# A change to a kernel

A Trainium2 kernel in raw Bass. Each change is traced through the code before it is run; then its result is given, and at the end why.

## The inputs

From the reference program:

~~~python
D_MODEL = 1024
BATCH = 1
SEQ = 512
DEPTH = 2
MLA_HEADS = 8
MLA_NOPE = 64
MLA_ROPE = 32
MLA_V = 64
MLA_Q_RANK = 256
MLA_KV_RANK = 128
ROPE_BASE = 10000.0
Q_BLOCK = 128
POS_MAX_OFFSET = 4096
MLSTM_HEADS = 4
MLSTM_DH = 64
MLSTM_CHUNK = 64
M_INIT = -1e30
SSD_HEADS = 4
SSD_HEADDIM = 64
SSD_GROUPS = 2
SSD_HPG = SSD_HEADS // SSD_GROUPS
SSD_STATE = 128
SSD_CONV = 5
SSD_CHUNK = 128
MLA_OUT = MLA_HEADS * MLA_V
MLSTM_W = MLSTM_HEADS * MLSTM_DH
SSD_INNER = SSD_HEADS * SSD_HEADDIM
MIX_WIDTH = MLA_OUT + MLSTM_W + SSD_INNER
SSD_CONV_DIM = SSD_INNER + 2 * SSD_GROUPS * SSD_STATE
IN_SIZES = (MLA_Q_RANK, MLA_KV_RANK, MLA_ROPE,
            MLSTM_W, MLSTM_W, MLSTM_W, MLSTM_W, 4 * MLSTM_HEADS,
            SSD_INNER, SSD_CONV_DIM, 2 * SSD_HEADS)
IN_WIDTH = sum(IN_SIZES)
N_GROUPS = 4
EXPERTS_PER_GROUP = 4
N_EXPERTS = N_GROUPS * EXPERTS_PER_GROUP
TOP_K = 2
D_EXPERT = 256
DEEPNORM_ALPHA = (2 * DEPTH) ** 0.25
DEEPNORM_BETA = (8 * DEPTH) ** -0.25
def setup_inputs(seed=0):
    out = dict(first_inputs(seed))
    for name, value in second_inputs(seed + 1).items():
        if name != "x":
            out[name + "_2"] = value
    return out
def setup_inputs(seed=0):
    import zlib
    import numpy as np
    out = dict(_drawn_inputs(seed))
    spreads = {}
    factors = {'mla_q_norm': 8.0,
     'mla_kv_norm': 8.0,
     'mlstm_norm': 8.0,
     'ssd_conv_b': 5.749,
     'ssd_d': 8.0,
     'ssd_norm': 6.686,
     'router_group_b': 7.279,
     'router_expert_b': 8.0,
     'norm_mix_w_2': 3.586,
     'gdn_norm_w_2': 17.921,
     'lru_conv_b_2': 8.977,
     'lru_gate_a_b_2': 198.424,
     'lru_gate_x_b_2': 53.082,
     'norm_mlp_w_2': 11.393,
     'final_norm_w_2': 22.054}
    for name, (base, spread) in spreads.items():
        noise = np.random.default_rng([zlib.crc32(name.encode()), seed]).standard_normal(out[name].shape)
        drawn = base * np.exp(spread * noise) if base else spread * noise
        out[name] = __import__('jax').numpy.asarray(drawn.astype(out[name].dtype))
    for name, factor in factors.items():
        out[name] = (out[name] * factor).astype(out[name].dtype)
    return out
~~~

## The kernel

This version passes the check below. Parts that the changes do not touch are left out, as marked.

~~~python
import math
from contextlib import ExitStack, contextmanager
import numpy as np
import concourse.bass as bass
from concourse import mybir
F32 = mybir.dt.float32
F32R = mybir.dt.float32r
I32 = mybir.dt.int32
ALU = mybir.AluOpType
ACT = mybir.ActivationFunctionType
AX = mybir.AxisListType
P = 128
S = 512
NT = S // P
# ... lines 15 to 20 left out
HEADS, NOPE, ROPE, VD = 8, 64, 32, 64
# ... lines 22 to 25 left out
C_QN, C_KVN, C_CW, C_CB, C_DS, C_SN, C_SGN, C_SB, C_AL, C_IB, C_MN, C_LG, C_LB, C_L2G, C_L2B, C_N = 0, 2, 3, 33, 39, 41, 43, 44, 45, 46, 47, 49, 57, 65, 73, 81
# ... lines 27 to 29 left out
TERMS = ((0, 0), (0, 1), (1, 0))
# ... lines 31 to 38 left out
def stage(nc, name, *names):
    with ExitStack() as ctx:
        sems = [ctx.enter_context(nc.semaphore(n, num=FIRST_SEM + i)) for i, n in enumerate(names)]
# ... lines 42 to 113 left out
def transpose_stage(nc, m, XS=None, loads=None, params=None):
    with stage(nc, "transpose_stage", "transposed", "xt_act", "xt_dve", "param_in") as (block, (transposed, xt_act, xt_dve, param_in)):
# ... lines 116 to 132 left out
        def _(act):
            chunks = range(KD) if XS else range(0, KD, 2)
            for k in chunks:
                act.wait_ge(transposed, k + 1)
                act.copy(XS[:, 0, k, :] if XS else m.XT[:, k, :], m.ps[k][:, :]).then_inc(xt_act, 1)
            act.wait_ge(xt_act, len(chunks))
        @block.vector
        def _(dve):
            if XS:
                for k in range(KD):
                    dve.wait_ge(xt_act, k + 1)
                    dve.tensor_tensor(XS[:, 1, k, :], m.ps[k][:, :], XS[:, 0, k, :].bitcast(F32), ALU.subtract).then_inc(xt_dve, 1)
                dve.wait_ge(xt_dve, KD)
            else:
                for k in range(1, KD, 2):
                    dve.wait_ge(transposed, k + 1)
                    dve.tensor_copy(m.XT[:, k, :], m.ps[k][:, :]).then_inc(xt_dve, 1)
                dve.wait_ge(xt_dve, KD // 2)
def in_projection(nc, m, layer, mx, a, XS, WS):
    names = ("unit_done", "home", "first_high", "first_low", "w_high", "w_low", "conv_step", "margins", "conv_done", "silu_done", "act_step", "biased", "abs_ready", "log_ready",
             "gate_step", "max_ready", "rows_ready", "cleared", "squares", "mean_log", "inv_rms", "kr_high", "k_high", "q_high", "q_low")
    with stage(nc, "in_projection", *names) as (block, sems):
        (unit_done, home, first_high, first_low, w_high, w_low, conv_step, margins, conv_done, silu_done, act_step, biased, abs_ready, log_ready,
         gate_step, max_ready, rows_ready, cleared, squares, mean_log, inv_rms, kr_high, k_high, q_high, q_low) = sems
        NB = 10
        COLS = 18
        GT, KV2, Q2, KR, XN, V, K0, Q0 = COLS, COLS + 1, COLS + 2, COLS + 3, COLS + 4, (COLS + 6, COLS + 7, COLS + 10, COLS + 11), COLS + 8, COLS + 9
        SQ = (m.XT[:, 6, :], mx.XN[:, 0:2, :].rearrange("p t n -> p (t n)"), mx.XN[:, 2:4, :].rearrange("p t n -> p (t n)"))
        RS = (m.XT[:, 4, :], m.XT[:, 3, :])
# ... lines 162 to 165 left out
        def _(sp):
            for i in range(4, NB):
                sp.wait_ge(w_low, i - 3)
                sp.dma_start(m.raw[:, i % 4, :], m.d["w_in"][bass.ds(layer, 1), i].rearrange("a p n -> p (a n)")).then_inc(m.raw_in[i % 4], 16)
            sp.wait_ge(w_low, NB - 2)
            sp.dma_start(m.w_mla, m.d["w_mla"][bass.ds(layer, 1)].rearrange("a p n -> p (a n)")).then_inc(m.mla_in, 16)
        @block.tensor
        def _(pe):
            for i in range(9):
                if i:
                    pe.wait_ge(w_low, i + 1)
                for g in (2 * i, 2 * i + 1):
# ... lines 178 to 180 left out
                    for k in range(KD):
# ... lines 182 to 184 left out
                        for hw, hx in TERMS:
                            last = pe.matmul(m.ps[g % 8][:, :], WS[:, i % 2, hw, at:at + P], XS[:, hx, k, :], start=(step == 0), stop=(step == 3 * KD - 1))
                            step += 1
                    last.then_inc(unit_done, 1)
            pe.wait_ge(home, GT - 7)
            pe.wait_ge(rows_ready, 1)
            for n, rows in enumerate((FS, SP)):
# ... lines 192 to 194 left out
            last.then_inc(unit_done, 1)
            pe.wait_ge(home, KV2 - 7)
            pe.wait_ge(squares, 3)
            pe.matmul(m.ps[KV2 % 8][:, :], m.ones[:, :], SQ[0], start=True, stop=True).then_inc(unit_done, 1)
            pe.wait_ge(home, Q2 - 7)
            pe.matmul(m.ps[Q2 % 8][:, :], m.ones[:, :], SQ[1], start=True, stop=False)
            pe.matmul(m.ps[Q2 % 8][:, :], m.ones[:, :], SQ[2], start=False, stop=True).then_inc(unit_done, 1)
            pe.wait_ge(home, KR - 7)
            pe.matmul(m.ps[KR % 8][64:128, :], m.AUX[:, A_DUP:A_DUP + 64], mx.KRT[:, :], start=True, stop=True).then_inc(unit_done, 1)
            for c in range(2):
# ... lines 205 to 208 left out
                last.then_inc(unit_done, 1)
            i = NB - 1
            pe.wait_ge(w_low, NB)
            for t in range(NT):
                if t == 2:
# ... lines 214 to 224 stand in the diff
                for k in range(KD):
                    for hw, hx in TERMS:
                        last = pe.matmul(m.ps[V[t] % 8][:, 0:256], XS[:, hx, k, t * P:(t + 1) * P], WS[:, i % 2, hw, k * 256:(k + 1) * 256],
                                         start=(step == 0), stop=(step == 3 * KD - 1))
                        step += 1
                last.then_inc(unit_done, 1)
        @block.scalar
        def _(act):
            link = Chain(act, act_step)
            for i in range(NB):
                act.wait_ge(m.raw_in[i % 4], 16 * (i // 4 + 1))
                if i >= 2:
                    act.wait_ge(unit_done, 2 * (i - 1))
                if i:
                    act.copy(WS[:, i % 2, 0, :], m.raw[:, i % 4, :]).then_inc(w_high, 1)
                else:
                    for half in range(2):
                        act.copy(WS[:, 0, 0, half * 1024:(half + 1) * 1024], m.raw[:, 0, half * 1024:(half + 1) * 1024]).then_inc(first_high, 1)
                if i == 2:
                    act.wait_ge(home, 2)
                    link(act.activation(mx.CO[R, 0:1], m.CP[R, C_AL:C_AL + 1], ACT.Exp))
                    link(act.mul(mx.CO[R, 0:1], mx.CO[R, 0:1], -1.0))
                    link(act.activation(mx.CO[R, 1:2], m.CP[R, C_SB:C_SB + 1], ACT.Identity, scale=m.CP[R, C_SGN:C_SGN + 1]))
                    link(act.activation(SC, SC, ACT.Identity, scale=m.CP[R, C_SGN:C_SGN + 1], bias=mx.CO[R, 1:2]))
                    link(act.activation(IG, IG, ACT.Identity, bias=m.CP[R, C_IB:C_IB + 1]))
# ... lines 250 to 257 left out
                if i == 7:
                    act.wait_ge(home, 10)
                    for c, width in ((2, 128), (0, 256), (1, 256)):
                        act.activation(SQ[(c + 1) % 3], mx.CQ[:, c, :], ACT.Square, scale=width ** -0.5).then_inc(squares, 1)
            for c in range(6):
                act.wait_ge(conv_done, c + 1)
                act.activation(mx.XC[:, c, :], mx.XC[:, c, :], ACT.Silu, bias=m.CP[:, C_CB + c:C_CB + c + 1]).then_inc(silu_done, 1)
# ... lines 265 to 267 left out
            for c, g in enumerate((KV2, Q2)):
                act.wait_ge(unit_done, g + 1)
                act.activation(RS[c], m.ps[g % 8][:, :], ACT.Ln, bias=1e-6).then_inc(mean_log, 1)
            for c in range(2):
                act.wait_ge(mean_log, c + 1)
                act.activation(RS[c], RS[c], ACT.Exp, scale=-0.5).then_inc(inv_rms, 1)
            act.wait_ge(unit_done, KR + 1)
            act.copy(a.KS[0][64:128, 0, :], m.ps[KR % 8][64:128, :]).then_inc(kr_high, 1)
            for c in range(2):
                act.activation(mx.O[:, c, :], mx.O[:, c, :], ACT.Sigmoid).then_inc(silu_done, 1)
            act.wait_ge(silu_done, 10)
            act.wait_ge(unit_done, K0 + 1)
            act.copy(a.KS[0][0:64, 0, :], m.ps[K0 % 8][0:64, :]).then_inc(k_high, 1)
            act.wait_ge(home, Q0 + 1)
            act.copy(a.QS[0][:, 0, :], Q0T).then_inc(q_high, 1)
            act.wait_ge(q_high, 1)
        @block.vector
        def _(dve):
# ... lines 286 to 296 left out
            def home_of(g):
                dve.wait_ge(unit_done, g + 1)
                return m.ps[g % 8]
            for half in range(2):
                cols = slice(half * 1024, (half + 1) * 1024)
                dve.wait_ge(first_high, half + 1)
                dve.tensor_tensor(WS[:, 0, 1, cols], m.raw[:, 0, cols], WS[:, 0, 0, cols].bitcast(F32), ALU.subtract).then_inc(first_low, 1)
            bank = home_of(0)
            dve.tensor_copy(mx.CQ[:, 2, :], bank[:, :]).then_inc(home, 1)
# ... lines 306 to 308 left out
            dve.tensor_tensor(mx.KRT[:, :], bank[:, :], m.KTAB[:, :], ALU.mult).then_inc(home, 1)
            for c in range(6):
# ... lines 311 to 320 left out
                if c == 5:
# ... lines 322 to 327 left out
                    gate(dve.tensor_tensor(FS, IG, CS, ALU.subtract))
# ... lines 329 to 333 left out
            for n, dst in enumerate([mx.CQ[:, 0, :], mx.CQ[:, 1, :], mx.Z[:, 0, :], mx.Z[:, 1, :], mx.MQ[:, 0, :], mx.MQ[:, 1, :]]):
# ... lines 335 to 339 left out
            for c in range(2):
                bank = home_of(16 + c)
                dve.tensor_copy(mx.O[:, c, :], bank[:, :]).then_inc(home, 1)
# ... lines 343 to 352 stand in the diff
            dve.tensor_tensor(a.KS[0][64:128, 1, :], m.ps[KR % 8][64:128, :],
                              a.KS[0][64:128, 0, :].bitcast(F32), ALU.subtract).then_inc(home, 1)
            for c in range(2):
# ... lines 356 to 358 left out
            for t in range(NT):
                if t == 2:
                    dve.wait_ge(k_high, 1)
                    dve.tensor_tensor(a.KS[0][0:64, 1, :], m.ps[K0 % 8][0:64, :], a.KS[0][0:64, 0, :].bitcast(F32), ALU.subtract).then_inc(home, 1)
                    bank = home_of(Q0)
# ... lines 364 to 368 left out
        def _(pool):
# ... lines 370 to 380 left out
            pool.sem_inc(w_low, 1)
            for i in range(1, NB):
                pool.wait_ge(w_high, i)
                pool.tensor_tensor(WS[:, i % 2, 1, :], m.raw[:, i % 4, :], WS[:, i % 2, 0, :].bitcast(F32), ALU.subtract).then_inc(w_low, 1)
            pool.wait_ge(q_high, 1)
            pool.tensor_tensor(a.QS[0][:, 1, :], Q0T, a.QS[0][:, 0, :].bitcast(F32), ALU.subtract).then_inc(q_low, 1)
            pool.wait_ge(q_low, 1)
def mla(nc, m, layer, mx, a):
    NI = HEADS * NT
    names = ("turn_copied", "q_done", "q_home", "q_high", "q_low",
             "k_done", "k_high", "k_low", "v_done", "v_high", "v_low", "scores", "neg_max", "probs", "inv_sum", "probs_normed",
             "probs_t", "pt_high", "pt_low", "pv", "head_home", "rows_out", "kq_high", "kq_low")
    with stage(nc, "mla", *names) as (block, sems):
        (turn_copied, q_done, q_home, q_high, q_low,
         k_done, k_high, k_low, v_done, v_high, v_low, scores, neg_max, probs, inv_sum, probs_normed,
         probs_t, pt_high, pt_low, pv, head_home, rows_out, kq_high, kq_low) = sems
        w = m.w_mla
        wq = w[:, 0:2048].rearrange("p (k n) -> p k n", k=2)
        wk = w[:, 2048:2560]
        wv = w[:, 2560:3072]
        PR = m.XT[:, 4:8, :]
        O, Q = m.ps[6], m.ps[7]
        @block.sync
# ... lines 404 to 426 stand in the diff
                    pe.wait_ge(k_low, h)
                    pe.wait_ge(q_low, h)
                    pe.wait_ge(turn_copied, 1)
                if i >= 4:
                    pe.wait_ge(probs, i - 3)
                for n, (hk, hq) in enumerate(TERMS):
                    last = pe.matmul(m.ps[i % 4][:, :], a.QS[h % 2][:, hq, t * P:(t + 1) * P], a.KS[h % 2][:, hk, :], start=(n == 0), stop=(n == 2))
                last.then_inc(scores, 1)
            def turned(i):
                pe.wait_ge(probs_normed, i + 1)
                if i >= 2:
                    pe.wait_ge(pt_low, i - 1)
# ... lines 439 to 468 stand in the diff
                    if t == 1 and h + 1 < HEADS:
                        key(h + 1)
                    if h == 0:
                        value(t)
        @block.scalar
        def _(act):
            def query_high(h):
# ... lines 476 to 478 left out
                act.copy(a.QS[h % 2][:, 0, :], a.QT[:, :]).then_inc(q_high, 1)
            def key_high(h):
                act.wait_ge(k_done, h)
# ... lines 482 to 499 stand in the diff
                        if t == 1:
                            query_high(h + 1)
                        if t == 2:
                            key_high(h + 1)
# ... lines 504 to 508 left out
                    if h == 0:
                        act.wait_ge(v_done, t + 1)
                        act.copy(a.VS[:, 0, t, :], O[:, :]).then_inc(v_high, 1)
                    if t == 3 and 1 <= h <= 4:
                        c, kq = divmod(h - 1, 2)
                        act.copy(mx.KQ[:, kq, 0, c, :], (mx.MK, mx.MQ)[kq][:, c, :]).then_inc(kq_high, 1)
            act.wait_ge(head_home, HEADS)
        @block.vector
        def _(dve):
            def query_home(h):
# ... lines 519 to 521 left out
                dve.tensor_tensor(a.QT[:, :], Q[:, :], m.TAB[:, :], ALU.mult).then_inc(q_home, 1)
            def key_low(h):
# ... lines 524 to 526 left out
                dve.tensor_tensor(a.KS[h % 2][0:64, 1, :], Q[0:64, :], a.KS[h % 2][0:64, 0, :].bitcast(F32), ALU.subtract).then_inc(k_low, 1)
            for step in range(NI + 4):
                h, t = divmod(step, NT)
                if step < NI:
# ... lines 531 to 534 left out
                if 1 <= step <= NI:
                    i = step - 1
                    dve.wait_ge(probs, i + 1)
                    if i >= 4:
                        dve.wait_ge(probs_normed, i - 3)
# ... lines 540 to 551 stand in the diff
                            query_home(h + 1)
                        if t == 2:
                            key_low(h + 1)
                    if h == 0:
                        dve.wait_ge(v_high, t + 1)
                        dve.tensor_tensor(a.VS[:, 1, t, :], O[:, :], a.VS[:, 0, t, :].bitcast(F32), ALU.subtract).then_inc(v_low, 1)
                    if t == 1 and 2 <= h <= 5:
                        c, kq = divmod(h - 2, 2)
                        dve.wait_ge(kq_high, h - 1)
                        dve.tensor_tensor(mx.KQ[:, kq, 1, c, :], (mx.MK, mx.MQ)[kq][:, c, :], mx.KQ[:, kq, 0, c, :].bitcast(F32), ALU.subtract).then_inc(kq_low, 1)
            dve.wait_ge(kq_low, 4)
        @block.gpsimd
        def _(pool):
            def query_low(h):
# ... lines 566 to 568 left out
                pool.tensor_tensor(a.QS[h % 2][:, 1, :], a.QT[:, :], a.QS[h % 2][:, 0, :].bitcast(F32), ALU.subtract).then_inc(q_low, 1)
            pool.tensor_copy(a.KS[1][64:128, :, :], a.KS[0][64:128, :, :]).then_inc(turn_copied, 1)
            pool.wait_ge(turn_copied, 1)
            for i in range(NI):
                h, t = divmod(i, NT)
                if t == 1 and h + 1 < HEADS:
# ... lines 575 to 581 stand in the diff
    row_of = [32 * d + h + (4 if kind == "ssd" else 0) for kind, h, d, _ in streams]
    last_of_base = {b: max(s for s, x in enumerate(streams) if x[3] == b) for b in range(6)}
    names = ("dve_step", "row_in0", "row_in1", "row_in2", "row_in3", "row_in4", "row_in5", "row_masked", "decay", "base_done", "weighted", "applied", "num_home", "den_home",
             "inv_den", "spread", "scaled", "centre_ready", "centred", "h_squares", "var_done", "log_done", "inv_std",
             "y_gated", "y_square0", "y_square1", "y_sums", "y_log", "y_inv", "y_done")
    with stage(nc, "scans", *names) as (block, sems):
# ... lines 588 to 591 left out
        RR, RB, RE = 6, 4, 6
        A, B = m.ps[4], m.ps[5]
        def span(d, j):
            return slice(j * P, S) if d == 0 else slice(0, (j + 1) * P)
        @block.sync
        def _(sp):
            for s in range(NS):
# ... lines 599 to 604 stand in the diff
                pool.wait_ge(row_in[s % RR], 16 * (s // RR + 1))
                if s >= RB:
                    pool.wait_ge(decay, 4 * (s - RB + 1))
                pool.tensor_tensor(blocks(g.RM[:, s % RB, :]), blocks(g.ROW[:, s % RR, :]), every_block(m.mask[:, streams[s][2], :]), ALU.add).then_inc(row_masked, 1)
            for s in range(4):
                masked(s)
            pool.tensor_tensor(g.CT[:, :], m.ident[:, :], m.AUX[:, A_BD:A_BD + P], ALU.subtract).then_inc(centre_ready, 1)
# ... lines 612 to 614 left out
            pool.tensor_tensor(g.YQ[:, 0, :], m.XT[:, 6, :], m.XT[:, 6, :], ALU.mult).then_inc(y_square0, 1)
# ... lines 616 to 618 left out
        def _(pe):
            def base(b, j):
                if b < 4:
                    rows = slice(64 * (b % 2), 64 * (b % 2) + 64)
                    for n, (hk, hq) in enumerate(TERMS):
# ... lines 624 to 634 left out
            def centre_of(c):
# ... lines 636 to 638 left out
                pe.matmul((A, B)[c][:, :], g.CT[:, :], g.NB[:, c, 0, :], start=True, stop=False)
                pe.matmul((A, B)[c][:, :], g.CT[:, :], g.NB[:, c, 1, :], start=False, stop=True).then_inc(centred, 1)
            def var_of(c):
# ... lines 642 to 644 left out
                pe.matmul((m.ps[6], m.ps[0])[c][:, :], m.AUX[:, A_BD:A_BD + P], g.NB[:, c, 0, :], start=True, stop=True).then_inc(var_done, 1)
# ... lines 646 to 650 left out
            for s, (kind, h, d, b) in enumerate(streams):
# ... lines 652 to 690 left out
        def _(act):
            def number_home(s):
                kind, h, d, b = streams[s]
                act.wait_ge(applied, 4 * s + 4)
                act.copy(g.NB[64 * (h % 2):64 * (h % 2) + 64, h // 2, d, :], m.ps[6 + d][64:128, :]).then_inc(num_home, 1)
            def squares_of(c):
                act.wait_ge(centred, c + 1)
                act.activation(g.NB[:, c, 0, :], (A, B)[c][:, :], ACT.Square).then_inc(h_squares, 1)
# ... lines 699 to 720 left out
            for c, bank in enumerate((m.ps[6], m.ps[0])):
                act.wait_ge(var_done, c + 1)
                act.activation(g.RS[:, c, :], bank[:, :], ACT.Ln, bias=1e-5).then_inc(log_done, 1)
            act.wait_ge(y_sums, 1)
            act.activation(g.YI[:, 0, :], m.ps[1][:, :], ACT.Ln, scale=1.0 / P, bias=1e-6).then_inc(y_log, 1)
            for c in range(2):
                act.wait_ge(log_done, c + 1)
                act.activation(g.RS[:, c, :], g.RS[:, c, :], ACT.Exp, scale=-0.5).then_inc(inv_std, 1)
# ... lines 729 to 731 left out
            act.activation(g.YQ[:, 1, :], m.XT[:, 7, :], ACT.Square).then_inc(y_square1, 1)
# ... lines 733 to 831 left out
        at = R_L1
# ... lines 833 to 1012 left out
def router(nc, m, r):
    names = ("dve_step", "hot_ready", "rank_done", "total_done", "exp_in", "exp_done", "copied")
    with stage(nc, "router", *names) as (block, (dve_step, hot_ready, rank_done, total_done, exp_in, exp_done, copied)):
# ... lines 1016 to 1030 left out
        def _(dve):
# ... lines 1032 to 1045 left out
            for g in range(NGR):
                hot = r.hg[:, :, g:g + 1].to_broadcast([P, NT, 4])
                part = lg[:, :, 4 + 4 * g:8 + 4 * g]
# ... lines 1049 to 1096 left out
def experts(nc, m, r, layer):
    names = ("hot_row", "table_done", "indexed", "dve_step", "xe_in0", "xe_in1", "ye_out0", "ye_out1", "gu_in0", "gu_in1", "gu_in2", "gu_in3", "dn_in0", "dn_in1", "row_t", "xe_high", "xe_low",
             "w_high", "w_low", "gate_up", "silu_done", "hidden", "ht_done", "ht_high", "ht_low", "down_high", "down_low", "down", "ye_low", "ye_up")
    with stage(nc, "experts", *names) as (block, sems):
        hot_row, table_done, indexed, dve_step, xe_in0, xe_in1, ye_out0, ye_out1, gu_in0, gu_in1, gu_in2, gu_in3, dn_in0, dn_in1, row_t, xe_high, xe_low, \
            w_high, w_low, gate_up, silu_done, hidden, ht_done, ht_high, ht_low, down_high, down_low, down, ye_low, ye_up = sems
# ... lines 1103 to 1329 left out
        at = R_L2
# ... lines 1331 to 1445 left out
def rms_transpose(nc, m, n, XS, gain, first, extra=None):
    names = ("squared", "inv", "act_step", "dve_step", "normed", "transposed", "xt_act", "xt_dve", "param_in", "first_high", "first_low")
    with stage(nc, "rms_transpose", *names) as (block, (squared, inv, act_step, dve_step, normed, transposed, xt_act, xt_dve, param_in, first_high, first_low)):
        first_loads, first_in, raw, WS = first
# ... lines 1450 to 1496 left out
def in_projection_2(nc, m, b, q):
    names = ("unit_done", "home_act", "home_dve", "w_high", "w_low", "conv_step", "conv_done", "margins", "silu_done", "gates_in", "gates_high", "gates_low",
             "act_step", "biased", "abs_ready", "log_ready", "rows_a", "rows_b", "rows_c", "squares", "sums", "logs", "inv", "scaled", "lru_step")
    with stage(nc, "in_projection_2", *names) as (block, sems):
        (unit_done, home_act, home_dve, w_high, w_low, conv_step, conv_done, margins, silu_done, gates_in, gates_high, gates_low,
         act_step, biased, abs_ready, log_ready, rows_a, rows_b, rows_c, squares, sums, logs, inv, scaled, lru_step) = sems
        raw = m.raw_in
        homes = [q.QB[:, c, 3:3 + S] for c in range(12)] + [b.Z[:, c, :] for c in range(4)]
        homes += [b.LX[:, c, 3:3 + S] for c in range(4)] + [b.LG[:, c, :] for c in range(4)]
        NU = len(homes)
        NB = NU // 2
# ... lines 1508 to 1519 left out
        RS = [m.XT[:, 4 + n, :] for n in range(4)]
# ... lines 1521 to 1970 left out
def gdn_sequence(nc, m, b, w):
    with stage(nc, "gdn_sequence", "w_done", "w_home", "v_done", "v_home", "o_done", "o_home", "s_done", "s_home", "dve_step") as (block, sems):
        w_done, w_home, v_done, v_home, o_done, o_home, s_done, s_home, dve_step = sems
# ... lines 1974 to 2140 left out
def feed_forward(nc, m, f, out):
    names = ("w_high", "w_low", "block_done", "unit_done", "tile_done", "relu_done", "squared", "u_high", "u_low", "summed", "final_squared", "final_early", "final_root", "final_step", "row_in", "finished", "out_done")
    QB = 8
    with stage(nc, "feed_forward", *names) as (block, sems):
        raw, (w_high, w_low, block_done, unit_done, tile_done, relu_done, squared, u_high, u_low, summed, final_squared, final_early, final_root, final_step, row_in, finished, out_done) = m.ff_in, sems
        @block.sync
        def _(sp):
            for n in range(4, 4 * QB):
                part, q = divmod(n, QB)
# ... lines 2150 to 2159 left out
        def _(act):
            act.sem_inc(block_done, 1)
            act.sem_inc(tile_done, 8)
            for n in range(1, 4 * QB):
                part, q = divmod(n, QB)
# ... lines 2165 to 2183 left out
        def _(pool):
            pool.sem_inc(w_low, 5)
            for n in range(1, 4 * QB):
                q = n % QB
                pool.wait_ge(w_high, n)
                pool.tensor_tensor(f.WS[:, q % 2, 1, :], f.ring[:, q % 4, :], f.WS[:, q % 2, 0, :].bitcast(F32), ALU.subtract).then_inc(w_low, 1)
        @block.tensor
        def _(pe):
            for parts in range(4):
                mine, other = 4 * (parts % 2), 4 - 4 * (parts % 2)
                for q in range(4):
                    pe.wait_ge(w_low, parts * QB + q + 5)
                    for c in range(2):
# ... lines 2197 to 2207 left out
                        last.then_inc(unit_done, 1)
                for q in range(4, QB):
                    half, kh = divmod(q - 4, 2)
                    pe.wait_ge(w_low, parts * QB + q + 5)
# ... lines 2212 to 2230 left out
        def _(dve):
# ... lines 2232 to 2240 left out
            for parts in range(4):
                mine, other = 4 * (parts % 2), 4 - 4 * (parts % 2)
                for u in range(8):
                    bank = m.ps[mine + u % 4][:, :]
                    dve.wait_ge(unit_done, parts * 8 + u + 1)
# ... lines 2246 to 2251 left out
                    dve.tensor_tensor(f.US[:, 1, u, :], f.SQ[:, u % 2, :], f.US[:, 0, u, :].bitcast(F32), ALU.subtract).then_inc(u_low, 1)
# ... lines 2253 to 2264 left out
def sb(nc, ctx, name, *shape):
    return ctx.enter_context(nc.sbuf_tensor(f"{name}_{nc.next_id()}", list(shape), F32))
def sbr(nc, ctx, name, *shape):
    return ctx.enter_context(nc.sbuf_tensor(f"{name}_{nc.next_id()}", list(shape), F32R))
def next_rows(nc, ctx):
    return ctx.enter_context(nc.sbuf_tensor(f"XS_{nc.next_id()}", [P, 2, KD, S], F32R, side="right"))
def build(nc, d, out):
    with ExitStack() as ctx:
        m = Bag()
        m.X = sb(nc, ctx, "X", P, NT, D)
        m.XT = sb(nc, ctx, "XT", P, KD, S)
# ... lines 2276 to 2282 left out
        m.CP = sb(nc, ctx, "CP", P, K_N)
# ... lines 2284 to 2291 left out
        m.ps = [ctx.enter_context(nc.psum_tensor(f"bank{i}", [P, S], F32)) for i in range(8)]
        weights_in = [([ctx.enter_context(nc.semaphore(f"raw_in{part}_{i}")) for i in range(4)], ctx.enter_context(nc.semaphore(f"mla_in{part}")),
                       ctx.enter_context(nc.semaphore(f"out_in{part}"))) for part in range(DEPTH + 1)]
        m.ff_in = [ctx.enter_context(nc.semaphore(f"ff_in{i}")) for i in range(4)]
        with ExitStack() as c1:
# ... lines 2297 to 2305 left out
            m.raw = sb(nc, c1, "raw", P, 4, KD * 256)
            m.w_mla = m.raw[:, 2:4, :].rearrange("p a n -> p (a n)")[:, 0:3072]
            columns = [m.CP, sb(nc, c1, "CP", P, C_N)]
            right = ExitStack()
            XS0 = next_rows(nc, right)
            for layer in range(DEPTH):
                one = bass.ds(layer, 1)
                m.CP = columns[layer % 2]
                m.raw_in, m.mla_in, m.out_in = weights_in[layer]
                def first_loads(sp, chunks, layer=layer):
                    for i in chunks:
                        sp.dma_start(m.raw[:, i, :], d["w_in"][bass.ds(layer, 1), i].rearrange("a p n -> p (a n)")).then_inc(weights_in[layer][0][i], 16)
                def layer_params(sp, sem, layer=layer):
                    one = bass.ds(layer, 1)
                    sp.dma_start(columns[layer % 2][:, 0:C_N], d["cols"][one].rearrange("a p n -> p (a n)")).then_inc(sem, 16)
# ... lines 2321 to 2323 left out
                with ExitStack() as c2:
                    mx = Bag()
                    mx.VX = sb(nc, c2, "VX", P, NT, 4, P)
                    mx.O = sb(nc, c2, "O", P, 2, S)
# ... lines 2328 to 2332 left out
                    mx.NM = sb(nc, c2, "NM", P, S)
                    mx.EM = sb(nc, c2, "EM", P, S)
                    mx.CO = sb(nc, c2, "CO", P, 2)
# ... lines 2336 to 2348 stand in the diff
                            in_projection(nc, m, layer, mx, a, XS0, WS)
                        right.close()
                        kept = ExitStack()
                        mx.KQ = kept.enter_context(nc.sbuf_tensor(f"KQ_{nc.next_id()}", [P, 2, 2, 2, S], F32R, side="right"))
                        a.QT = sb(nc, c3, "QT", P, S)
# ... lines 2354 to 2360 stand in the diff
                        mla(nc, m, layer, mx, a)
                    with ExitStack() as c3:
                        g = Bag()
                        g.E = sb(nc, c3, "E", P, 6, S)
# ... lines 2365 to 2367 left out
                        g.NB = sb(nc, c3, "NB", P, 2, 2, S)
                        kept.close()
                        g.HS = c3.enter_context(nc.sbuf_tensor(f"HS_{nc.next_id()}", [P, 2, S], F32, side="right"))
                        g.CT = sb(nc, c3, "CT", P, P)
                        g.RS = c3.enter_context(nc.sbuf_tensor(f"RS_{nc.next_id()}", [P, 2, S], F32, side="right"))
                        g.YQ = c3.enter_context(nc.sbuf_tensor(f"YQ_{nc.next_id()}", [P, 2, S], F32, side="right"))
# ... lines 2374 to 2380 stand in the diff
                    ln.ST = sb(nc, c2, "ST", P, NT, 2, 6)
                    ln.MV = sb(nc, c2, "MV", P, NT, 2)
                    ln.IV = sb(nc, c2, "IV", P, NT)
                    ln.SH = sb(nc, c2, "SH", P, NT)
                    with ExitStack() as c3:
                        XS = sbr(nc, c3, "XS", P, 2, KD, S)
                        WS = sbr(nc, c3, "WS", P, 4, 2, KD * 256)
# ... lines 2388 to 2390 left out
                        if layer:
                            ln.GB2 = sb(nc, c3, "GB2", P, 2 * D)
                        norm_stage(nc, m, ln, layer, XS, WS)
                    with ExitStack() as c3:
# ... lines 2395 to 2409 left out
                        r.VAL = sbr(nc, c3, "VAL", P, NT, NE, 2)
                        r.HOT = sbr(nc, c3, "HOT", P, 2, NT, P)
# ... lines 2412 to 2414 left out
                        with ExitStack() as c4:
                            late = sb(nc, c4, "GU", P, KD * S)
                            r.GU = [m.raw[:, 2 * n:2 * n + 2, :].rearrange("p a n -> p (a n)") for n in range(2)] + [late[:, :], m.XT[:, :, :].rearrange("p k n -> p (k n)")]
                            r.WS = sbr(nc, c4, "WS", P, 2, 2, 4 * S)
                            r.XS = sbr(nc, c4, "XS", P, 2, 2, KD, P)
                            r.DN = sb(nc, c4, "DN", P, 2, 2 * D)
                            r.YE = sb(nc, c4, "YE", P, 2, D)
                            r.H = ln.GB[:, 0:2 * FE].rearrange("p (a n) -> p a n", a=2)
                            r.HT = sbr(nc, c4, "HT", P, 2, 2 * P)
                            r.DS = sbr(nc, c4, "DS", P, 2, 2 * D)
# ... lines 2425 to 2430 left out
                        with ExitStack() as c4:
                            r.MIX = sb(nc, c4, "MIX", P, NT, 2 * D)
                            if layer + 1 < DEPTH:
                                XS0 = next_rows(nc, right)
                                combine_turn(nc, m, ln, r, XS0, lambda sp, chunks: first_loads(sp, chunks, layer + 1),
                                             lambda sp, sem: layer_params(sp, sem, layer + 1))
# ... lines 2437 to 2440 left out
        with ExitStack() as c1:
# ... lines 2442 to 2457 left out
            with ExitStack() as c2:
# ... lines 2459 to 2461 left out
                def params(sp, sem):
                    sp.dma_start(m.CP[:, 0:K_N], d["cols_2"]).then_inc(sem, 16)
# ... lines 2464 to 2496 left out
                    w.S = sb(nc, c4, "S", P, GH, P)
# ... lines 2498 to 2544 left out
def layer_arrays(i):
# ... lines 2546 to 2564 left out
    w_mla = np.concatenate([tiles(uq), ukv[..., :NOPE].reshape(L, P, 512), ukv[..., NOPE:].reshape(L, P, 512)], -1)
    w_out = np.stack([tiles(i["w_out"][:, S * kh:S * (kh + 1), S * half:S * (half + 1)]) for kh in range(2) for half in range(2)], 1)
# ... lines 2567 to 2615 left out
    for half in range(2):
        at = slice(64 * half, 64 * half + 64)
# ... lines 2618 to 2660 left out
~~~

## The check

Each version is built for the chip and then run in the instruction-level simulator with its race detector on. The run must end, and the outputs must be finite and agree with the reference within bounds. A version can fail by a data race, a semaphore race, a deadlock, NaN or inf, wrong values, a read of memory that it has not written, or a refusal by the build. The simulator fills memory that was never written with NaN and refuses most reads of bytes that still belong to an earlier tile.

## Change 1, to the kernel above

~~~diff
--- before.py
+++ after.py
@@ -214,11 +214,11 @@
                     pe.wait_ge(m.mla_in, 16)
                     pe.wait_ge(home, K0 - 7)
                     pe.wait_ge(home, KV2 + 1)
-                    pe.matmul(m.ps[K0 % 8][0:64, :], m.w_mla[:, 2048:2112], mx.CQ[:, 2, :], start=True, stop=True).then_inc(unit_done, 1)
+                    pe.matmul(m.ps[K0 % 8][0:64, :], m.w_mla[:, 2048:2112], mx.CN[:, 2, :], start=True, stop=True).then_inc(unit_done, 1)
                     pe.wait_ge(home, Q0 - 7)
                     pe.wait_ge(home, Q2 + 1)
                     for k in range(2):
-                        last = pe.matmul(m.ps[Q0 % 8][:, :], m.w_mla[:, k * 1024:k * 1024 + P], mx.CQ[:, k, :], start=(k == 0), stop=(k == 1))
+                        last = pe.matmul(m.ps[Q0 % 8][:, :], m.w_mla[:, k * 1024:k * 1024 + P], mx.CN[:, k, :], start=(k == 0), stop=(k == 1))
                     last.then_inc(unit_done, 1)
                 pe.wait_ge(home, V[t] - 7)
                 step = 0
@@ -343,10 +343,11 @@
             bank = home_of(GT)
             dve.tensor_copy(mx.GN[:, :, :, :].rearrange("p a t r -> p (a t r)"), bank[:, 0:2 * NT * GR]).then_inc(home, 1)
             dve.wait_ge(inv_rms, 1)
-            dve.scalar_tensor_tensor(out=mx.CQ[:, 2, :], in0=mx.CQ[:, 2, :], scalar=m.CP[:, C_KVN:C_KVN + 1], in1=RS[0], op0=ALU.mult, op1=ALU.mult).then_inc(home, 1)
+            dve.wait_ge(w_low, NB - 1)
+            dve.scalar_tensor_tensor(out=mx.CN[:, 2, :], in0=mx.CQ[:, 2, :], scalar=m.CP[:, C_KVN:C_KVN + 1], in1=RS[0], op0=ALU.mult, op1=ALU.mult).then_inc(home, 1)
             dve.wait_ge(inv_rms, 2)
             for c in range(2):
-                last = dve.scalar_tensor_tensor(out=mx.CQ[:, c, :], in0=mx.CQ[:, c, :], scalar=m.CP[:, C_QN + c:C_QN + c + 1],
+                last = dve.scalar_tensor_tensor(out=mx.CN[:, c, :], in0=mx.CQ[:, c, :], scalar=m.CP[:, C_QN + c:C_QN + c + 1],
                                                 in1=RS[1], op0=ALU.mult, op1=ALU.mult)
             last.then_inc(home, 1)
             dve.wait_ge(kr_high, 1)
@@ -404,23 +405,21 @@
         def _(sp):
             sp.dma_start(m.gate_dram, mx.NM[0:GR, :]).then_inc(rows_out, 16)
             sp.wait_ge(rows_out, 16)
-            for q in range(2):
-                sp.dma_start(m.raw[:, q, :], m.d["w_out"][bass.ds(layer, 1), q].rearrange("a p n -> p (a n)")).then_inc(m.out_in, 16)
         @block.tensor
         def _(pe):
             def query(h):
                 if h >= 2:
                     pe.wait_ge(k_low, h - 1)
                 for k in range(2):
-                    last = pe.matmul(Q[:, :], wq[:, k, h * P:(h + 1) * P], mx.CQ[:, k, :], start=(k == 0), stop=(k == 1))
+                    last = pe.matmul(Q[:, :], wq[:, k, h * P:(h + 1) * P], mx.CN[:, k, :], start=(k == 0), stop=(k == 1))
                 last.then_inc(q_done, 1)
             def key(h):
                 pe.wait_ge(q_home, h)
-                pe.matmul(Q[0:64, :], wk[:, h * 64:(h + 1) * 64], mx.CQ[:, 2, :], start=True, stop=True).then_inc(k_done, 1)
+                pe.matmul(Q[0:64, :], wk[:, h * 64:(h + 1) * 64], mx.CN[:, 2, :], start=True, stop=True).then_inc(k_done, 1)
             def value(t):
                 if t >= 1:
                     pe.wait_ge(v_low, t)
-                pe.matmul(O[:, :], mx.CQ[:, 2, t * P:(t + 1) * P], wv, start=True, stop=True).then_inc(v_done, 1)
+                pe.matmul(O[:, :], mx.CN[:, 2, t * P:(t + 1) * P], wv, start=True, stop=True).then_inc(v_done, 1)
             def scores_of(i):
                 h, t = divmod(i, NT)
                 if t == 0 and h:
@@ -439,30 +438,25 @@
                 for k in range(NT):
                     last = pe.transpose(m.ps[4 + i % 2][:, k * P:(k + 1) * P], PR[:, i % 4, k * P:(k + 1) * P], m.ident[:, :])
                 last.then_inc(probs_t, 1)
-            def values_of(u, ks):
-                h, half = divmod(u, 2)
-                if ks[0] == 0:
-                    pe.wait_ge(pt_low, 2 * u + 2)
-                    if u == 0:
+            def values_of(h, k):
+                if k == 0:
+                    pe.wait_ge(pt_low, NT * (h + 1))
+                    if h == 0:
                         pe.wait_ge(v_low, NT)
-                    if half == 0 and h >= 1:
+                    if h:
                         pe.wait_ge(head_home, h)
-                n = 0
-                for k in ks:
-                    for hv, hp in TERMS:
-                        last = pe.matmul(O[0:64, half * 256:(half + 1) * 256], a.VS[:, hv, k, h * 64:(h + 1) * 64], a.PT[:, u % 3, hp, k, :],
-                                         start=(k == 0 and n == 0), stop=(k == NT - 1 and n == 3 * len(ks) - 1))
-                        n += 1
+                for n, (hv, hp) in enumerate(TERMS):
+                    last = pe.matmul(O[0:64, :], a.VS[:, hv, k, h * 64:(h + 1) * 64], a.PT[:, h % 2, hp, k, :],
+                                     start=(k == 0 and n == 0), stop=(k == NT - 1 and n == 2))
                 last.then_inc(pv, 1)
-            for step in range(NI + 6):
+            for step in range(NI + 8):
                 h, t = divmod(step, NT)
                 if step < NI:
                     scores_of(step)
                 if 3 <= step < NI + 3:
                     turned(step - 3)
-                if step >= 6:
-                    u, part = divmod(step - 6, 2)
-                    values_of(u, (2 * part, 2 * part + 1))
+                if step >= 8:
+                    values_of(*divmod(step - 8, NT))
                 if step < NI:
                     if t == 0 and h + 1 < HEADS:
                         query(h + 1)
@@ -482,18 +476,18 @@
                 if h >= 2:
                     act.wait_ge(scores, NT * (h - 1))
                 act.copy(a.KS[h % 2][0:64, 0, :], Q[0:64, :]).then_inc(k_high, 1)
-            for step in range(NI + 7):
+            for step in range(NI + 9):
                 h, t = divmod(step, NT)
                 if 4 <= step < NI + 4:
                     i = step - 4
                     act.wait_ge(probs_t, i + 1)
-                    u = i // 2
-                    if u >= 3:
-                        act.wait_ge(pv, 2 * (u - 2))
-                    act.copy(a.PT[:, u % 3, 0, :, i % 2 * P:(i % 2 + 1) * P], m.ps[4 + i % 2][:, :].rearrange("p (k n) -> p k n", k=NT)).then_inc(pt_high, 1)
-                if step >= 10 and t == 2:
-                    hp = (step - 10) // NT
-                    act.wait_ge(pv, 4 * (hp + 1))
+                    hi, ti = divmod(i, NT)
+                    if hi >= 2:
+                        act.wait_ge(pv, NT * (hi - 1))
+                    act.copy(a.PT[:, hi % 2, 0, :, ti * P:(ti + 1) * P], m.ps[4 + i % 2][:, :].rearrange("p (k n) -> p k n", k=NT)).then_inc(pt_high, 1)
+                if step >= 12 and t == 0:
+                    hp = (step - 12) // NT
+                    act.wait_ge(pv, NT * (hp + 1))
                     act.copy(m.XT[64 * (hp % 2):64 * (hp % 2) + 64, hp // 2, :], O[0:64, :]).then_inc(head_home, 1)
                 if step < NI:
                     if h + 1 < HEADS:
@@ -540,12 +534,12 @@
                     dve.reciprocal(a.RC[:, i % 4:i % 4 + 1], a.SM[:, i % 4:i % 4 + 1]).then_inc(inv_sum, 1)
                 if step >= 4:
                     i = step - 4
-                    u = i // 2
+                    hi, ti = divmod(i, NT)
                     dve.wait_ge(pt_high, i + 1)
-                    if u >= 3:
-                        dve.wait_ge(pv, 2 * (u - 2))
-                    dve.tensor_tensor(a.PT[:, u % 3, 1, :, i % 2 * P:(i % 2 + 1) * P], m.ps[4 + i % 2][:, :].rearrange("p (k n) -> p k n", k=NT),
-                                      a.PT[:, u % 3, 0, :, i % 2 * P:(i % 2 + 1) * P].bitcast(F32), ALU.subtract).then_inc(pt_low, 1)
+                    if hi >= 2:
+                        dve.wait_ge(pv, NT * (hi - 1))
+                    dve.tensor_tensor(a.PT[:, hi % 2, 1, :, ti * P:(ti + 1) * P], m.ps[4 + i % 2][:, :].rearrange("p (k n) -> p k n", k=NT),
+                                      a.PT[:, hi % 2, 0, :, ti * P:(ti + 1) * P].bitcast(F32), ALU.subtract).then_inc(pt_low, 1)
                 if step < NI:
                     if h + 1 < HEADS:
                         if t == 0:
@@ -575,7 +569,7 @@
                     query_low(h + 1)
                 pool.wait_ge(inv_sum, i + 1)
                 pool.tensor_scalar(PR[:, i % 4, :], PR[:, i % 4, :], a.RC[:, i % 4:i % 4 + 1], None, ALU.mult).then_inc(probs_normed, 1)
-def scans(nc, m, mx, g):
+def scans(nc, m, layer, mx, g):
     streams = [("mlstm", h, d, h) for h in range(4) for d in range(2)]
     streams += [("ssd", h, d, 4 + h // 2) for h in range(4) for d in range(2)]
     NS = len(streams)
@@ -599,6 +593,9 @@
                 if s >= RR:
                     sp.wait_ge(decay, 4 * (s - RR + 1))
                 sp.dma_start(g.ROW[:, s % RR, :], m.gate_dram[row_of[s]:row_of[s] + 1, :].to_broadcast([P, S])).then_inc(row_in[s % RR], 16)
+                if s in (RR + 1, RR + 3):
+                    q = (s - RR) // 2
+                    sp.dma_start(m.raw[:, q, :], m.d["w_out"][bass.ds(layer, 1), q].rearrange("a p n -> p (a n)")).then_inc(m.out_in, 16)
         @block.gpsimd
         def _(pool):
             def masked(s):
@@ -2336,13 +2333,14 @@
                     mx.GN = sb(nc, c2, "GN", P, 2, NT, GR)
                     mx.XN = sb(nc, c2, "XN", P, NT, 256)
                     with ExitStack() as c3:
-                        mx.CQ = sb(nc, c3, "CQ", P, 3, S)
-                        mx.KRT = sb(nc, c3, "KRT", P, S)
+                        mx.CN = m.raw[:, 0, 0:3 * S].rearrange("p (c n) -> p c n", c=3)
                         mx.TP = m.XT[:, 7, :]
                         a = Bag()
                         a.QS = [sbr(nc, c3, "QS", P, 2, S)]
                         a.KS = [sbr(nc, c3, "KS", P, 2, S)]
                         with ExitStack() as c4:
+                            mx.CQ = sb(nc, c4, "CQ", P, 3, S)
+                            mx.KRT = sb(nc, c4, "KRT", P, S)
                             WS = sbr(nc, c4, "WS", P, 2, 2, KD * 256)
                             if layer == 0:
                                 transpose_stage(nc, m, XS0, first_loads, layer_params)
@@ -2354,7 +2352,7 @@
                         a.QS.append(sbr(nc, c3, "QS", P, 2, S))
                         a.KS.append(sbr(nc, c3, "KS", P, 2, S))
                         a.VS = sbr(nc, c3, "VS", P, 2, NT, S)
-                        a.PT = sbr(nc, c3, "PT", P, 3, 2, NT, 256)
+                        a.PT = sbr(nc, c3, "PT", P, 2, 2, NT, S)
                         a.NM = sb(nc, c3, "NM", P, 4)
                         a.SM = sb(nc, c3, "SM", P, 4)
                         a.RC = sb(nc, c3, "RC", P, 4)
@@ -2374,7 +2372,7 @@
                         g.YI = c3.enter_context(nc.sbuf_tensor(f"YI_{nc.next_id()}", [P, 2, S], F32, side="right"))
                         g.DEN = sb(nc, c3, "DEN", P, S)
                         g.RD = sb(nc, c3, "RD", P, S)
-                        scans(nc, m, mx, g)
+                        scans(nc, m, layer, mx, g)
                 with ExitStack() as c2:
                     ln = Bag()
                     ln.GB = sb(nc, c2, "GB", P, 2 * D)
~~~

### Trace

1. The diff in order.
 - `in_projection`, PE: the K0 and Q0 matmuls read `mx.CN` in place of `mx.CQ`.
 - `in_projection`, DVE: new `dve.wait_ge(w_low, NB - 1)`; the three normalised rows go to `mx.CN`.
 - `mla`, SP: both `w_out` loads removed. PE: `query`, `key`, `value` read `mx.CN`; `values_of(h, k)` takes a whole head, 512 columns in bank 6, and the loop runs NI+8 steps.
 - `mla`, ACT and DVE: `a.PT` indexed by `hi % 2`, new `pv` thresholds, head copy at step 12 and after.
 - `scans`: takes `layer`, and SP loads `w_out` at s = 7 and 9.
 - `build`: `CN` is a view of `raw` slot 0, `CQ` and `KRT` move to `c4`, `PT` becomes [P,2,2,4,512].

2. Are slot 0's bytes free when `CN` is written? `CN` covers floats 0..1535 of the slot's 2048. Slot 0 holds blocks 0, 4 and 8. ACT copies block i and raises `w_high` to i. Pool starts `w_low` at 1 by `pool.sem_inc(w_low, 1)`, then block i raises it to i+1. Block 8 gives 9 = NB-1, exactly the new wait. ACT's read of block 8 precedes pool's through `w_high`, and the DMA for block 8 precedes ACT's through `raw_in`. Block 9 is in slot 1, and `w_mla` is in slots 2 and 3. No DMA of this stage writes slot 0 after block 8. The write is ordered after every printed use.

3. Can that wait hang? `inv_rms` comes from ACT after its loop over all ten blocks, so `w_high` is already 9 and pool needs nothing further from DVE to reach 9. `w_low` is raised by pool alone, so no other increment can satisfy the wait. It is met.

4. Who writes `CN` before its first read? Row 2 is written by the op whose increment PE awaits as `home >= KV2 + 1`; rows 0 and 1 come before `home >= Q2 + 1`. ACT's squares still read `CQ`, which is now not overwritten. `CN` is F32 like `CQ`, with 512 contiguous elements per row. `out` and `in0` both lie in SBUF from partition 0, and the matmul operands are both F32 in SBUF. In `mla`, PE reads all three rows, and no printed access there writes slot 0 now that the `w_out` loads are gone. This is why their removal matters.

5. The moved loads: s = 7 gives q = 0, s = 9 gives q = 1. Each adds 16 to `m.out_in`, 32 in all, as before, and the row loads around them keep their own semaphores. The q = 0 load overwrites `CN` in `scans`, after `mla` has ended. PE's last `CN` reads are `key(7)` and earlier, whose results the later scores need through `k_low`. The stage body's end is left out; but buffers of `c3` are released at the same point. The consumer's wait on `out_in` is also left out; the total it sees is unchanged. The old loads could be in flight throughout `scans`, so slots 0 and 1 were unused there before.

6. Space. Per partition, `CQ` is 6144 bytes and `KRT` 2048, together 8192. `PT` was 3·2·4·256·4 = 24576 and is 2·2·4·512·4 = 32768, +8192. The `mla` sum is unchanged. During `in_projection` `CQ` and `KRT` are still live, so that sum is also unchanged. No printed line of `mla` still names `mx.CQ` or `mx.KRT`.

7. `values_of` counts. PE steps 8..39 give (0,0)..(7,3), so `pv` reaches 32. At k = 0 it waits `pt_low >= 4(h+1)`, meaning all four query tiles of both parts of the head. The destination in `PT` is [key, k, query], filled by `ti*P`; one k slice has 512 queries, one full 2 KiB bank. Start is only at k = 0, n = 0; stop is at k = 3, n = 2. The groups interleaved with it are in banks 0-5 and 7. The start clears bank 6 once per head, and twelve matmuls accumulate. Values are right.

8. Bank 6 reuse. `value(0..3)` runs at steps 0..3 with ACT and DVE readers; values (0,0) at step 8 waits `v_low >= 4`, which follows `v_high`. For h >= 1, PE waits `head_home >= h`. ACT copies head hp at step 12+4hp after `pv >= 4(hp+1)`. Steps run 0..40, and step 40 gives hp = 7, so all eight copies occur and `act.wait_ge(head_home, HEADS)` is met. No engine touches the bank during another's access.

9. `PT` reuse: heads alternate over two slots. Head 2's first write is i = 8, waiting `pv >= 4`: all of head 0 read. Head 7 waits `pv >= 24`, heads 0..5 complete, and slot 1 last held head 5. Both ACT and DVE wait for it. Closed for high and low parts.

10. Does that wait form a cycle? First case: ACT step 12 copies i = 8, needing `probs_t >= 9` from `turned(8)` at PE step 11 and `pv = 4` from values (0,3), later in PE step 11. PE step 11 needs `probs >= 8`, `probs_normed >= 9` and `pt_low >= 7`. The last is DVE step 10, fed by ACT step 10. None needs ACT step 12. PE step 12 then needs `pt_low >= 8` (DVE step 11) and `head_home >= 1`, which ACT raises at step 12 before its own probability work.

11. General case for head h: values (h,0) is at PE step 4h+8. `pt_low 4h+4` is DVE step 4h+7. `head_home h` is ACT step 4h+8, needing `probs_t 4h+5` and `pv 4h`, both from PE step 4h+7. `query` follows in PE's same step, and `query_home` on DVE waits for it only after DVE has issued its low copy. That copy waits on `pt_high 4h+5`, issued first in ACT's step. No cycle. Middle, h = 3: PE step 20 needs DVE 19 and ACT 20, which needs PE 19. Last, h = 7: PE step 36 needs `pt_low 32` from DVE step 35, DVE's last, and `head_home 7` from ACT step 36, where only `pv 28` remains, from PE step 35.

12. Banks 4 and 5: `turned(i)` still waits `pt_low >= i-1`, after ACT's and DVE's reads of tile i-2. Head outputs go to XT rows 0..3, while `PR` is rows 4..7. No overlap.

13. Weighing: no fault was found. The riskiest new access is the DVE write of `CN` over weight block 8, closed by `dve.wait_ge(w_low, NB - 1)`; next is the `PT` reuse, closed by `pv >= NT * (hi - 1)`. What remains uncertain is unseen lines that might name `CQ` in `mla`, or slot 0. The forecast is a pass.

Verdict before the run: it passes the check (chance of passing: 88 in 100).

### Result

The version passed the check. It also gave the right result on a Trainium2 chip.

## Why change 1 passed

A near version was refused by the build:

~~~text
AssertionError: ran out of SBUF while allocating tensor PT_1250 (dt.float32r[128, 2, 2, 4, 512]); need 32768B, have 27296B (base=185664, top=212960)
  line 2654, in kernel: build(nc, d, out)
  line 2353, in build: a.PT = sbr(nc, c3, "PT", P, 2, 2, NT, S)
  line 2264, in sbr: return ctx.enter_context(nc.sbuf_tensor(f"{name}_{nc.next_id()}", list(shape), F32R))
~~~

From that version to this one (the hunks that bear on the fault; 4 others are left out):

~~~diff
--- before.py
+++ after.py
@@ -215,9 +215,9 @@
                     pe.wait_ge(home, K0 - 7)
                     pe.wait_ge(home, KV2 + 1)
-                    pe.matmul(m.ps[K0 % 8][0:64, :], m.w_mla[:, 2048:2112], mx.CQ[:, 2, :], start=True, stop=True).then_inc(unit_done, 1)
+                    pe.matmul(m.ps[K0 % 8][0:64, :], m.w_mla[:, 2048:2112], mx.CN[:, 2, :], start=True, stop=True).then_inc(unit_done, 1)
                     pe.wait_ge(home, Q0 - 7)
                     pe.wait_ge(home, Q2 + 1)
                     for k in range(2):
-                        last = pe.matmul(m.ps[Q0 % 8][:, :], m.w_mla[:, k * 1024:k * 1024 + P], mx.CQ[:, k, :], start=(k == 0), stop=(k == 1))
+                        last = pe.matmul(m.ps[Q0 % 8][:, :], m.w_mla[:, k * 1024:k * 1024 + P], mx.CN[:, k, :], start=(k == 0), stop=(k == 1))
                     last.then_inc(unit_done, 1)
                 pe.wait_ge(home, V[t] - 7)
@@ -344,8 +344,9 @@
             dve.tensor_copy(mx.GN[:, :, :, :].rearrange("p a t r -> p (a t r)"), bank[:, 0:2 * NT * GR]).then_inc(home, 1)
             dve.wait_ge(inv_rms, 1)
-            dve.scalar_tensor_tensor(out=mx.CQ[:, 2, :], in0=mx.CQ[:, 2, :], scalar=m.CP[:, C_KVN:C_KVN + 1], in1=RS[0], op0=ALU.mult, op1=ALU.mult).then_inc(home, 1)
+            dve.wait_ge(w_low, NB - 1)
+            dve.scalar_tensor_tensor(out=mx.CN[:, 2, :], in0=mx.CQ[:, 2, :], scalar=m.CP[:, C_KVN:C_KVN + 1], in1=RS[0], op0=ALU.mult, op1=ALU.mult).then_inc(home, 1)
             dve.wait_ge(inv_rms, 2)
             for c in range(2):
-                last = dve.scalar_tensor_tensor(out=mx.CQ[:, c, :], in0=mx.CQ[:, c, :], scalar=m.CP[:, C_QN + c:C_QN + c + 1],
+                last = dve.scalar_tensor_tensor(out=mx.CN[:, c, :], in0=mx.CQ[:, c, :], scalar=m.CP[:, C_QN + c:C_QN + c + 1],
                                                 in1=RS[1], op0=ALU.mult, op1=ALU.mult)
             last.then_inc(home, 1)
@@ -405,6 +406,4 @@
             sp.dma_start(m.gate_dram, mx.NM[0:GR, :]).then_inc(rows_out, 16)
             sp.wait_ge(rows_out, 16)
-            for q in range(2):
-                sp.dma_start(m.raw[:, q, :], m.d["w_out"][bass.ds(layer, 1), q].rearrange("a p n -> p (a n)")).then_inc(m.out_in, 16)
         @block.tensor
         def _(pe):
@@ -413,13 +412,13 @@
                     pe.wait_ge(k_low, h - 1)
                 for k in range(2):
-                    last = pe.matmul(Q[:, :], wq[:, k, h * P:(h + 1) * P], mx.CQ[:, k, :], start=(k == 0), stop=(k == 1))
+                    last = pe.matmul(Q[:, :], wq[:, k, h * P:(h + 1) * P], mx.CN[:, k, :], start=(k == 0), stop=(k == 1))
                 last.then_inc(q_done, 1)
             def key(h):
                 pe.wait_ge(q_home, h)
-                pe.matmul(Q[0:64, :], wk[:, h * 64:(h + 1) * 64], mx.CQ[:, 2, :], start=True, stop=True).then_inc(k_done, 1)
+                pe.matmul(Q[0:64, :], wk[:, h * 64:(h + 1) * 64], mx.CN[:, 2, :], start=True, stop=True).then_inc(k_done, 1)
             def value(t):
                 if t >= 1:
                     pe.wait_ge(v_low, t)
-                pe.matmul(O[:, :], mx.CQ[:, 2, t * P:(t + 1) * P], wv, start=True, stop=True).then_inc(v_done, 1)
+                pe.matmul(O[:, :], mx.CN[:, 2, t * P:(t + 1) * P], wv, start=True, stop=True).then_inc(v_done, 1)
             def scores_of(i):
                 h, t = divmod(i, NT)
@@ -596,4 +594,7 @@
                     sp.wait_ge(decay, 4 * (s - RR + 1))
                 sp.dma_start(g.ROW[:, s % RR, :], m.gate_dram[row_of[s]:row_of[s] + 1, :].to_broadcast([P, S])).then_inc(row_in[s % RR], 16)
+                if s in (RR + 1, RR + 3):
+                    q = (s - RR) // 2
+                    sp.dma_start(m.raw[:, q, :], m.d["w_out"][bass.ds(layer, 1), q].rearrange("a p n -> p (a n)")).then_inc(m.out_in, 16)
         @block.gpsimd
         def _(pool):
@@ -2333,6 +2334,5 @@
                     mx.XN = sb(nc, c2, "XN", P, NT, 256)
                     with ExitStack() as c3:
-                        mx.CQ = sb(nc, c3, "CQ", P, 3, S)
-                        mx.KRT = sb(nc, c3, "KRT", P, S)
+                        mx.CN = m.raw[:, 0, 0:3 * S].rearrange("p (c n) -> p c n", c=3)
                         mx.TP = m.XT[:, 7, :]
                         a = Bag()
@@ -2340,4 +2340,6 @@
                         a.KS = [sbr(nc, c3, "KS", P, 2, S)]
                         with ExitStack() as c4:
+                            mx.CQ = sb(nc, c4, "CQ", P, 3, S)
+                            mx.KRT = sb(nc, c4, "KRT", P, S)
                             WS = sbr(nc, c4, "WS", P, 2, 2, KD * 256)
                             if layer == 0:
~~~

The place most easily broken is SBUF space in `mla`. `a.PT` grows from 3·2·4·256·4 = 24576 bytes per partition to 2·2·4·512·4 = 32768, which is 8192 more. The near version had this `PT` but kept `mx.CQ` (6144 bytes) and `mx.KRT` (2048) in `c3`, alive through `mla`. Its message reads "need 32768B, have 27296B", 5472 short. That limit comes from the message.

Here both stand in `c4`, which closes before `PT` is allocated. That frees 8192 bytes, so 35488 are available and 2720 remain after `PT`, as with the old `PT`.

The saving requires the normalised rows to live elsewhere: `mx.CN = m.raw[:, 0, 0:3 * S]`. By the code, slot 0 last holds weight block 8. Pool brings `w_low` to 9 when it has finished reading that block, and `dve.wait_ge(w_low, NB - 1)` holds the write of `CN` until then. Pool's read follows ACT's through `w_high`.

The `w_out` load into slot 0, formerly in `mla`, would overwrite `CN` while PE reads it; it now runs in `scans` at s = 7. The near version's run shows only the space fault. Dropping the wait, or leaving the loads in `mla`, is not run.

The trace in hindsight. The forecast was right. Step 6 decided it: +8192 for `PT` against 6144 + 2048 moved out of `c3`. It formed no total, but the message's figures confirm the balance. Steps 2 to 5 closed the price of the move, the reuse of slot 0. Steps 4, 5 and 6 leaned on left-out lines: other uses of slot 0 or `CQ` in `mla`, the end of the stage body, and the consumer's wait on `out_in`. Step 10 also placed ACT's probability work in lines left out. The pass settles those doubts for the simulator, and the chip's right result shows no harm in that run.

To carry over. When a larger buffer is paid for by ending others early and moving their live data into a reused staging slot, add up the bytes live together, then check that the slot's last reader is awaited before the first write and that later loads into it come after the last read.
